# A change to a kernel

A Trainium2 kernel in raw Bass. Each change is traced through the code before it is run; then its result is given, and at the end why.

## The inputs

From the reference program:

~~~python
D_MODEL = 2048
BATCH = 1
SEQ = 256
DEPTH = 1
DEC_BATCH = 8
DEC_SEQ = 8
PAST_LEN = 2048
PAGE_SIZE = 128
D_MIX = 2 * D_MODEL
D_SSM = D_MIX // 2
D_CONV = D_MIX - D_SSM
SSD_HEAD_DIM = 64
SSD_HEADS = D_SSM // SSD_HEAD_DIM
SSD_GROUPS = 4
SSD_REP = SSD_HEADS // SSD_GROUPS
SSD_STATE = 128
SSD_CONV_W = 4
SSD_CHUNK = 128
D_XBC = D_SSM + 2 * SSD_GROUPS * SSD_STATE
CONF_CONV_W = 31
D_FF = 4 * D_MODEL
Z_END = D_SSM
XBC_END = Z_END + D_XBC
DT_END = XBC_END + SSD_HEADS
N_IN = DT_END + 2 * D_CONV
EPS = 1e-6
kernel_name = "hymba_ssd_conformer_sandwich_decoder_step"
_drawn_inputs = setup_inputs
def setup_inputs(seed: int = 0) -> dict:
    key = jax.random.key(seed)
    ks = jax.random.split(key, 24)
    nrm = lambda k, s, sc: jax.random.normal(k, s, jnp.float32) * sc
    dt0 = jnp.exp(jax.random.uniform(ks[8], (DEPTH, SSD_HEADS), jnp.float32) * (math.log(0.1) - math.log(0.001)) + math.log(0.001))
    dt_bias = dt0 + jnp.log(-jnp.expm1(-dt0))
    a_log = jnp.log(jax.random.uniform(ks[9], (DEPTH, SSD_HEADS), jnp.float32, 1.0, 16.0))
    return {
        "x_prompt": nrm(ks[0], (BATCH, SEQ, D_MODEL), 1.0),
        "x_sample": nrm(ks[1], (DEC_BATCH, DEC_SEQ, D_MODEL), 1.0),
        "state_ssm": nrm(ks[2], (DEPTH, DEC_BATCH, SSD_HEADS, SSD_HEAD_DIM, SSD_STATE), 0.3),
        "state_ssd_conv": nrm(ks[3], (DEPTH, DEC_BATCH, SSD_CONV_W - 1, D_XBC), 1.0),
        "state_conformer_conv": nrm(ks[4], (DEPTH, DEC_BATCH, CONF_CONV_W - 1, D_CONV), 0.5),
        "w_in": nrm(ks[5], (DEPTH, D_MODEL, N_IN), D_MODEL ** -0.5),
        "ssd_conv_w": nrm(ks[6], (DEPTH, SSD_CONV_W, D_XBC), SSD_CONV_W ** -0.5),
        "ssd_conv_b": nrm(ks[7], (DEPTH, D_XBC), 0.02),
        "dt_bias": dt_bias,
        "a_log": a_log,
        "d_skip": 1.0 + nrm(ks[10], (DEPTH, SSD_HEADS), 0.1),
        "ssd_norm_w": 1.0 + nrm(ks[11], (DEPTH, D_SSM), 0.05),
        "conf_conv_w": nrm(ks[12], (DEPTH, CONF_CONV_W, D_CONV), CONF_CONV_W ** -0.5),
        "conf_conv_b": nrm(ks[13], (DEPTH, D_CONV), 0.02),
        "conf_norm_w": 1.0 + nrm(ks[14], (DEPTH, D_CONV), 0.05),
        "conf_norm_b": nrm(ks[15], (DEPTH, D_CONV), 0.02),
        "w_out": nrm(ks[16], (DEPTH, D_MIX, D_MODEL), D_MIX ** -0.5),
        "norm_pre_mix": 1.0 + nrm(ks[17], (DEPTH, D_MODEL), 0.05),
        "norm_post_mix": 1.0 + nrm(ks[18], (DEPTH, D_MODEL), 0.05),
        "norm_pre_mlp": 1.0 + nrm(ks[19], (DEPTH, D_MODEL), 0.05),
        "norm_post_mlp": 1.0 + nrm(ks[20], (DEPTH, D_MODEL), 0.05),
        "w_up": nrm(ks[21], (DEPTH, D_MODEL, D_FF), D_MODEL ** -0.5),
        "w_down": nrm(ks[22], (DEPTH, D_FF, D_MODEL), D_FF ** -0.5),
    }
def setup_inputs(seed=0):
    import zlib
    import numpy as np
    out = dict(_drawn_inputs(seed))
    spreads = {}
    factors = {'conf_conv_b': 3.335, 'conf_norm_b': 6.93}
    for name, (base, spread) in spreads.items():
        noise = np.random.default_rng([zlib.crc32(name.encode()), seed]).standard_normal(out[name].shape)
        drawn = base * np.exp(spread * noise) if base else spread * noise
        out[name] = __import__('jax').numpy.asarray(drawn.astype(out[name].dtype))
    for name, factor in factors.items():
        out[name] = (out[name] * factor).astype(out[name].dtype)
    return out
~~~

## The kernel

This version passes the check below. Parts that the changes do not touch are left out, as marked.

~~~python
from contextlib import ExitStack
import numpy as np
import concourse.bass as bass
from concourse import mybir
F32 = mybir.dt.float32
F32R = mybir.dt.float32r
BF16 = mybir.dt.bfloat16
ALU = mybir.AluOpType
ACT = mybir.ActivationFunctionType
ds = bass.ds
P = 128
D = 2048
NT = D // P
SEQ = 256
NB, DS = 8, 8
TOK = SEQ + NB * DS
HEADS, HD, GROUPS, STATE = 32, 64, 4, 128
D_XBC = D + 2 * GROUPS * STATE
NX = D_XBC // P
# ... lines 20 to 24 left out
PEXT = HALO + SEQ
SEXT = HALO + DS
VLEN = PEXT + NB * SEXT
XPEXT = XHALO + SEQ
XSEXT = XHALO + DS
XLEN = XPEXT + NB * XSEXT
VNEW = HALO + NB * DS
XNEW = XHALO + NB * XHALO
# ... lines 33 to 44 left out
class Steps:
    def __init__(self, sem):
        self.sem, self.at, self.made = sem, 0, 0
    def inc(self, ins):
        ins.then_inc(self.sem, 1)
        self.at = self.at + 1
        self.made += 1
        return self.at
    def enter(self, i, first, per):
        self.top, self.per, self.first = self.at, per, first
        self.at = (i - first) * per + self.top
# ... lines 56 to 58 left out
        self.at = self.top + turns * self.per
def build(nc, x_prompt, x_sample, state_ssm, state_ssd_conv, state_conf, w_in, ssd_conv_w, ssd_conv_b,
# ... lines 61 to 63 left out
    with ExitStack() as ctx:
        def sem(name):
            return ctx.enter_context(nc.semaphore(name))
# ... lines 67 to 69 left out
        def place(name, shape, dt=F32, at=None):
            size = int(np.prod(shape[1:])) * (2 if dt == BF16 else 4)
            size = -(-size // 32) * 8
            off = cursor[0] if at is None else at
            if at is None:
                cursor[0] += size
            assert off + size <= 53200, (name, off, size)
            return nc.alloc_sbuf_tensor_at(name, shape, dt, offset=base + 4 * off)
# ... lines 78 to 87 left out
        xb = place("xb", [P, NX, TOK], at=ar + NT * VLEN)
# ... lines 89 to 92 left out
        sst = place("sst", [NB * XHALO, D_XBC], at=ar + 15360)
        pcv = place("pcv", [4 * TAPS, 4, P], at=ar + 18432)
        pvec = place("pvec", [P, P], at=ar + 18944)
        pssd = place("pssd", [(XTAPS + 1) * NX, P], at=ar + 19072)
        pmx0 = place("pmx0", [NT, P], at=ar + 19200)
# ... lines 98 to 104 stand in the diff
        h0t = place("h0t", [P, NB, P], at=sc + 2816)
        pst = place("pst", [P, P], at=sc + 3840)
        s0s = place("s0s", [P, P], at=sc + 3968)
        yoff = place("yoff", [P, 192], at=sc + 4096)
# ... lines 109 to 118 left out
        ident = place("ident", [P, P])
# ... lines 120 to 127 left out
        blk = place("blk", [P, NB])
# ... lines 129 to 134 left out
        sm = cursor[0]
        xs = place("xs", [P, NX, NB * XHALO])
# ... lines 137 to 144 left out
        sqb = [place("sqb0", [P, 4, TOK]), place("sqb1", [P, 4, TOK], at=sm + 640),
               place("sqb2", [P, 4, TOK], at=sm + 1920)]
# ... lines 147 to 151 left out
        hw = place("hw", [HEADS, 8, TOK], at=ar + 18432)
        hst = place("hst", [96, TOK], at=ar + 18432 + 8 * TOK)
        hb = place("hb", [HEADS, 3, TOK], BF16, at=ar + 18432 + 9 * TOK)
        wgt = place("wgt", [P, 2, TOK], at=sm)
# ... lines 156 to 162 stand in the diff
        acc2 = place("acc2", [P, 2, TOK], at=sm + 640)
        rh = place("rh", [P, 2, TOK], at=sm + 1280)
        hs = place("hs", [P, 2, TOK], at=sm + 1920)
        t4 = place("t4", [P, 4, TOK], at=sm + 2560)
        rb2 = place("rb2", [P, TOK], at=sm + 3840)
        q1 = place("q1", [P, TOK], at=sm + 4160)
        q1s = place("q1s", [P, TOK], at=sm + 5440)
        diag = place("diag", [P, 3, P], at=sm + 2560)
        qq = place("qq", [P, TOK], at=sm + 4480)
        sqm = place("sqm", [P, 2, TOK], at=sm + 4800)
        rcol = place("rcol", [P, 4], at=sm + 640 + 640)
        scol = place("scol", [P, 4], at=sm + 640 + 648)
        sqx = place("sqx", [P, NT, TOK], at=ar + NT * VLEN + NX * TOK)
        ps = ctx.enter_context(nc.psum_tensor("ps", [P, 8, 512], F32))
# ... lines 177 to 183 left out
        dve_step, pool_step = sem("dve_step"), sem("pool_step")
# ... lines 185 to 208 left out
            sem("var_root"), sem("cn_done"), sem("silu_done"))
        bt_trans, btok_ready, bm_ready, cb_done = (
            sem("bt_trans"), sem("btok_ready"), sem("bm_ready"), sem("cb_done"))
        xtile_trans, xd_ready, seg_done, exp_done, mixw_done = (
# ... lines 213 to 220 stand in the diff
            sem("y_done"), sem("y_read"), sem("g_done"))
        hout_out, pst_out = sem("hout_out"), sem("pst_out")
        gss_done, gn_mm, gn_root, gn_done = sem("gss_done"), sem("gn_mm"), sem("gn_root"), sem("gn_done")
        gn_kept = sem("gn_kept")
# ... lines 225 to 243 left out
        def v_sample(t, n, lo, hi):
            return vx[:, ds(t, n), PEXT:VLEN].rearrange("p n (b j) -> p n b j", b=NB)[:, :, :, lo:hi]
        def v_sample1(t, lo, hi):
            return vx[:, t, PEXT:VLEN].rearrange("p (b j) -> p b j", b=NB)[:, :, lo:hi]
        def seqs(ap):
            return ap.rearrange("p (b j) -> p b j", b=NB)
# ... lines 250 to 257 left out
        def _(sp):
            sp.dma_start(xn[0:NB * DS, 2, :], x_sample.rearrange("b s d -> (b s) d")).then_inc(x_in[2], 16)
# ... lines 260 to 326 left out
            for k, (g, c) in enumerate(OUT_BLOCKS):
# ... lines 328 to 337 left out
        def _(pool):
            st = Steps(pool_step)
            pool.memset(ident[:], 0.0)
# ... lines 341 to 349 left out
            v = st.inc(pool.memset(blk[:], 1.0))
            pool.wait_ge(pool_step, v)
            for m in (ident, identb):
# ... lines 353 to 358 left out
            third = seqs(mtri[:, SEQ:TOK])
            v = st.inc(pool.affine_select(out=third, in_=third, compare_op=ALU.is_ge, fill=0.0, base=64,
                                          pattern=[[DS, NB], [1, DS]], channel_multiplier=-1))
            pool.wait_ge(pool_step, v)
            pool.affine_select(out=third, in_=third, compare_op=ALU.is_ge, fill=0.0, base=-64,
                               pattern=[[-DS, NB], [0, DS]], channel_multiplier=1)
            for part in range(3):
                v = st.inc(pool.affine_select(out=sel[:], in_=sel[:], compare_op=ALU.not_equal, fill=1.0,
# ... lines 367 to 369 left out
            v = st.inc(pool.affine_select(out=blk[:], in_=blk[:], compare_op=ALU.is_ge, fill=0.0, base=-64,
                                          pattern=[[-DS, NB]], channel_multiplier=1))
            pool.wait_ge(pool_step, v)
            pool.affine_select(out=blk[:], in_=blk[:], compare_op=ALU.is_ge, fill=0.0, base=64 + DS - 1,
                               pattern=[[DS, NB]], channel_multiplier=-1).then_inc(consts, 1)
# ... lines 375 to 387 left out
            def gather_v(i):
# ... lines 389 to 392 left out
                pool.tensor_copy(vst[:, :, 0:HALO], v_prompt(2 * i, 2, SEQ, PEXT))
# ... lines 394 to 396 left out
            def store_v(i):
                pool.wait_ge(vtok_ready, i + 1)
                pool.dma_start(p_cc[0, 0, :, ds(256 * i, 256)], vtok[0:HALO, :]).then_inc(vout, 16)
                pool.dma_start(s_cc[0, :, HALO - DS:HALO, ds(256 * i, 256)], vtok[HALO:VNEW, :]
                               ).then_inc(vout, 16)
            def sum_tile(j):
# ... lines 403 to 405 left out
                pool.tensor_tensor(msum[:, 0:SEQ], msum[:, 0:SEQ], vx[:, j, 0:SEQ], ALU.add)
                st.inc(pool.tensor_tensor(seqs(msum[:, SEQ:TOK]), seqs(msum[:, SEQ:TOK]),
                                          v_sample1(j, 0, DS), ALU.add))
# ... lines 409 to 434 left out
            pool.dma_start(s_cc[0, :, 0:HALO - DS, :], state_conf[0, :, DS:HALO, :]).then_inc(old_rows, 16)
# ... lines 436 to 529 left out
            pool.tensor_tensor(acc2[:, 0, :], acc2[:, 0, :], acc2[:, 1, :], ALU.add).then_inc(acc_done, 1)
# ... lines 531 to 540 left out
            pool.tensor_tensor(acc2[:, 0, :], acc2[:, 0, :], acc2[:, 1, :], ALU.add).then_inc(acc_done, 1)
# ... lines 542 to 545 left out
        def _(act):
# ... lines 547 to 550 left out
            def split(pair, kq, width=256):
# ... lines 552 to 554 left out
                act.activation(whi[:, kq, :, 0:width], raw[:, kq, :, 0:width], ACT.Copy).then_inc(hi_done, 1)
# ... lines 556 to 560 left out
            for r, c in enumerate((2, 0, 1)):
# ... lines 562 to 570 left out
                if r == 0:
                    act.wait_ge(pmx_trans, 1)
                    act.activation(pmx[:], ps[:, 4, 480:480 + NT], ACT.Copy).then_inc(pmx_done, 1)
# ... lines 574 to 586 left out
            def x_keep(t):
                act.activation(xt0[:, t, :], ps[:, 4 + t % 4, 0:TOK], ACT.Copy).then_inc(x_copied, 1)
# ... lines 589 to 608 left out
            def conv_states(batch):
                act.wait_ge(xt_stored, 16)
                act.wait_ge(dt_mm, 1)
                for t in range(2 * batch, 2 * batch + 2):
                    act.wait_ge(cst_trans, t + 1)
                    act.activation(v_sample1(t, 0, HALO), ps[:, 7 - 3 * (t % 2), 0:NB * HALO].rearrange(
                        "p (b j) -> p b j", b=NB), ACT.Copy).then_inc(cst_done, 1)
            def xconv_states(h):
                act.wait_ge(sst_trans, h + 1)
                act.activation(xs[:, 12 * h:12 * h + 12, :], ps[:, 5, 0:288].rearrange("p (t r) -> p t r", t=12),
                               ACT.Copy).then_inc(sst_done, 1)
# ... lines 620 to 642 left out
            def v_rows(i):
# ... lines 644 to 646 left out
                act.activation(vtok[:], ps[0:VNEW, 5, 0:256], ACT.Copy).then_inc(vtok_ready, 1)
            def conv_begin(j):
# ... lines 649 to 651 left out
                act.activation(vacc()[:, 0:SEQ], vx[:, j, k:k + SEQ], ACT.Identity, scale=w, bias=b)
                act.activation(seqs(vacc()[:, SEQ:TOK]), v_sample1(j, k, k + DS), ACT.Identity, scale=w,
# ... lines 654 to 679 left out
            act.activation(par[:, :, R_CONV:R_CONV + TAPS].rearrange("p t r -> p r t"),
                           ps[:, 5, 0:TAPS * NT].rearrange("p (r t) -> p r t", t=NT), ACT.Copy)
            act.activation(par[:, :, R_VEC:NROW].rearrange("p t r -> p r t"),
                           ps[:, 6, 0:P].rearrange("p (r t) -> p r t", t=NT), ACT.Copy)
            act.activation(sw[:].rearrange("p t r -> p r t"),
                           ps[:, 6, P:P + (XTAPS + 1) * NX].rearrange("p (r t) -> p r t", t=NX), ACT.Copy
                           ).then_inc(par_done, 1)
            act.wait_ge(dt_mm, 1)
            act.activation(dsum[:], ps[:, 4, 0:TOK], ACT.Copy).then_inc(dt_copied, 1)
# ... lines 689 to 692 left out
            def xbc_evac(i, p):
# ... lines 694 to 698 left out
                buf = xe[:, p, :, XPEXT:XLEN].rearrange("p n (b j) -> p n b j", b=NB)
                act.activation(buf[:, :, :, 0:XHALO],
                               xs[:, ds(4 * i + 2 * p, 2), :].rearrange("p n (b j) -> p n b j", b=NB), ACT.Copy)
                act.activation(xe[:, p, :, XHALO:XPEXT], ps[:, 2 * p:2 * p + 2, 0:SEQ], ACT.Copy)
                act.activation(buf[:, :, :, XHALO:XSEXT],
                               ps[:, 2 * p:2 * p + 2, SEQ:TOK].rearrange("p n (b j) -> p n b j", b=NB),
                               ACT.Copy).then_inc(read_act, 1)
# ... lines 706 to 711 left out
            def xbc_silu(i, p):
                act.wait_ge(xconv_done, 2 * i + p + 1)
                for n in range(2):
                    t = 4 * i + 2 * p + n
                    act.activation(xb[:, t, 0:SEQ], xacc(n)[:, 0:SEQ], ACT.Silu)
                    last = act.activation(seqs(xb[:, t, SEQ:TOK]), seqs(xacc(n)[:, XPEXT:XLEN])[:, :, 0:DS],
                                          ACT.Silu)
                last.then_inc(xb_done, 1)
            def x_rows(i):
# ... lines 721 to 723 left out
                act.activation(xtok[:], ps[0:XNEW, 5, :], ACT.Copy).then_inc(xtok_ready, 1)
# ... lines 725 to 762 left out
            def square_group(gg):
# ... lines 764 to 767 left out
                act.activation(buf[:, :, 0:SEQ], v_prompt(4 * gg, 4, 0, SEQ), ACT.Square)
                for n in range(4):
                    last = act.activation(seqs(buf[:, n, SEQ:TOK]), v_sample1(4 * gg + n, 0, DS), ACT.Square)
# ... lines 771 to 804 left out
            def store_h(T):
# ... lines 806 to 808 left out
                act.wait_ge(pst_done, T + 1)
                act.dma_start(p_ssm[0, 0].rearrange("(t e) p n -> (e p) t n", e=2)[:, T], pst[:]
# ... lines 811 to 820 left out
            def gate_keep(g):
                act.wait_ge(gn_mm, g + 1)
                act.activation(gss[:, g, :], ps[:, 5, 0:TOK], ACT.Copy).then_inc(gn_kept, 1)
            def gate_root(g):
                act.wait_ge(gn_kept, g + 1)
                act.activation(gss[:, g, :], gss[:, g, :], ACT.Sqrt, bias=eps[:, 0:1], scale=float(GROUPS)
                               ).then_inc(rooted, 1)
            def gate_hi(g):
                act.wait_ge(gn_done, g + 1)
                for t in range(4 * g, 4 * g + 4):
                    act.activation(ghi[:, t, :], zg[:, t, :], ACT.Copy, scale=par[:, t, R_SSD:R_SSD + 1]
                                   ).then_inc(ghi_done, 1)
            def wc(i, final=False):
                for j in range(4):
                    T = 4 * i + j
                    first = isinstance(i, int) and i == 0 and j == 0
# ... lines 837 to 843 stand in the diff
                    else:
                        act.wait_ge(y_done, T)
                    decay(T, 0)
                    act.wait_ge(h0_trans, T + 1)
                    act.activation(h0t[:, 0:4, :], ps[:, 6, :].rearrange("p (b n) -> p b n", b=4), ACT.Copy)
                    act.activation(h0t[:, 4:8, :], ps[:, 7, :].rearrange("p (b n) -> p b n", b=4), ACT.Copy
                                   ).then_inc(h0t_ready, 1)
# ... lines 851 to 856 left out
                    if j == 1 and i >= 1:
                        gate_keep(i - 1)
                    ahead(Q_WC, i, 2 * j + 1)
                    act.wait_ge(ecb_mm, T + 1)
# ... lines 861 to 868 stand in the diff
                        act.wait_ge(weights_used, 4 * (Q_WC + 2 * i + p) + 4)
                        act.activation(mix[:, ds(4 * i + 2 * p, 2), :], gemm_bank(0), ACT.Copy
                                       ).then_inc(read_act, 1)
                    if j == 1 and i >= 1:
# ... lines 873 to 906 left out
            for t in range(NT):
                act.wait_ge(xp_done, t + 1)
                act.activation(ahi[:, t, :], mix[:, t, :], ACT.Copy, scale=par[:, t, R_PREMLP:R_PREMLP + 1]
# ... lines 910 to 916 left out
            def hidden(q, i, p):
# ... lines 918 to 921 left out
                act.activation(hhi[:, ds(4 * i + 2 * p, 2), :], hs[:], ACT.Copy).then_inc(hhi_done, 1)
# ... lines 923 to 927 left out
            def scaled(t):
                act.activation(yw[t // 12][:, t % 12, :], ya[:, t, :], ACT.Copy,
                               scale=par[:, t, R_POSTMLP:R_POSTMLP + 1]).then_inc(yw_done, 1)
            def keep_rows(g):
                act.wait_ge(x1_trans, g + 1)
                act.activation(yo[:, 0:2, 512 * g:512 * g + 512], ps[:, 4:6, :], ACT.Copy)
                rows, col = slice(64 * (g % 2), 64 * (g % 2) + 64), 1024 * (g // 2)
                act.activation(yo[rows, 2, col:col + 512], ps[0:64, 6, :], ACT.Copy).then_inc(x1_rows, 1)
# ... lines 936 to 948 left out
            def down(q, i, last=False):
                for c in range(8):
                    if not (last and c >= 6):
                        ahead(q_down(q), i, c)
                    if c % 4 == 3 and isinstance(q, int) and q == 0:
                        p = c // 4
                        act.wait_ge(weights_used, 4 * (q_down(q) + 2 * i + p) + 4)
                        act.activation(ya[:, ds(4 * i + 2 * p, 2), :], gemm_bank(p), ACT.Copy
# ... lines 957 to 988 left out
            for k, (g, c) in enumerate(OUT_BLOCKS):
                if c == 1:
                    act.wait_ge(out_done, k + 1)
                    act.dma_start(y_prompt[0, P:SEQ, 512 * g:512 * g + 512], yo[:, 1, 512 * g:512 * g + 512]
# ... lines 993 to 1001 left out
        def _(dve):
# ... lines 1003 to 1012 left out
            dve.memset(xn[NB * DS:P, 2, :], 0.0).then_inc(xs_done, 1)
# ... lines 1014 to 1017 left out
            for r, c in enumerate((2, 0, 1)):
                n = P if c < 2 else NB * DS
# ... lines 1020 to 1054 left out
            dve.tensor_copy(pvec[(R_DSKIP - R_VEC) * NT:(R_DSKIP - R_VEC + 1) * NT, :].rearrange("a (h p) -> a h p", p=HD),
                            dsk[(R_DSKIP - R_VEC) * NT:(R_DSKIP - R_VEC + 1) * NT, :].unsqueeze(2).to_broadcast([NT, 2, HD])).then_inc(dsk_done, 1)
            dve.wait_ge(wdt_in, 16)
            dve.tensor_tensor(wdt[:], wdt[:], pmx[:].unsqueeze(2).to_broadcast([P, NT, HEADS]), ALU.mult
                              ).then_inc(wdt_done, 1)
            dve.tensor_tensor(dfold[:], ident[:, 0:2 * HEADS], ident[:, 2 * HEADS:P], ALU.add).then_inc(fold_step, 1)
# ... lines 1061 to 1063 left out
            def chain(ins):
                dve.wait_ge(dve_step, st.inc(ins))
# ... lines 1066 to 1068 left out
            def dt_part(c):
# ... lines 1070 to 1090 left out
                if c == 3:
# ... lines 1092 to 1103 left out
                    dve.tensor_tensor(seqs(hw[:, DL, SEQ:TOK]),
                                      seqs(hw[:, E, SEQ:TOK])[:, :, DS - 1:DS].to_broadcast([HEADS, NB, DS]),
                                      seqs(hw[:, E, SEQ:TOK]), ALU.subtract).then_inc(dt_dve, 1)
# ... lines 1107 to 1125 left out
            def make_v(i):
                dve.wait_ge(weights_used, 8 if isinstance(i, int) and i == 0 else 4 * (Q_GLU + 2 * i + 1) + 4)
                dve.wait_ge(read_act, i + 1)
                dve.tensor_tensor(v_prompt(2 * i, 2, HALO, PEXT), ps[:, 2:4, 0:SEQ], sg[:, :, 0:SEQ], ALU.mult)
                for n in range(2):
                    last = dve.tensor_tensor(v_sample1(2 * i + n, HALO, SEXT), seqs(ps[:, 2 + n, SEQ:TOK]),
                                             seqs(sg[:, n, SEQ:TOK]), ALU.mult)
# ... lines 1133 to 1136 left out
            def conv(j, c):
# ... lines 1138 to 1141 left out
                acc = (vacc()[:, 0:SEQ], seqs(vacc()[:, SEQ:TOK]))
                for k in range(CUTS[c] - 1, CUTS[c + 1] - 1, -1):
                    src = (vx[:, j, k:k + SEQ], v_sample1(j, k, k + DS))
                    for s in range(2):
                        if k < TAPS - 2:
                            dve.wait_ge(dve_step, part_at[s])
                        ins = dve.scalar_tensor_tensor(
                            out=acc[s] if k else src[s], in0=src[s], scalar=par[:, j, R_CONV + k:R_CONV + k + 1],
                            in1=acc[s], op0=ALU.mult, op1=ALU.add)
                        if k == 0 and s == 1:
                            ins.then_inc(conv_turn, 1)
                        else:
                            part_at[s] = st.inc(ins)
# ... lines 1155 to 1175 left out
            def xconv(i, p):
                dve.wait_ge(xacc_begun, 2 * i + p + 1)
                last_at = [0] * 2
                for k in range(XTAPS - 2, -1, -1):
                    for n in range(2):
# ... lines 1181 to 1184 left out
                        ins = dve.scalar_tensor_tensor(out=acc, in0=xe[:, p, n, k:k + XLEN - XHALO],
                                                       scalar=sw[:, t, k:k + 1], in1=acc, op0=ALU.mult,
                                                       op1=ALU.add)
                        if k == 0 and n == 1:
                            ins.then_inc(xconv_done, 1)
                        else:
                            last_at[n] = st.inc(ins)
# ... lines 1192 to 1217 left out
            row_p = row[:, 0:SEQ].unsqueeze(1).to_broadcast([P, 4, SEQ])
            row_s = seqs(row[:, SEQ:TOK]).unsqueeze(1).to_broadcast([P, 4, NB, DS])
            def center(gg):
                v = v_prompt(4 * gg, 4, 0, SEQ)
                dve.tensor_tensor(v, v, row_p, ALU.subtract)
                v = v_sample(4 * gg, 4, 0, DS)
                dve.tensor_tensor(v, v, row_s, ALU.subtract).then_inc(cent_done, 1)
            def normalize(gg):
                dve.wait_ge(weights_used, 4 * (Q_WC - 1) + gg + 1)
                out = cf[:, 4 * gg:4 * gg + 4, :]
                dve.tensor_tensor(out[:, :, 0:SEQ], v_prompt(4 * gg, 4, 0, SEQ), row_p, ALU.mult)
                dve.tensor_tensor(out[:, :, SEQ:TOK].rearrange("p n (b j) -> p n b j", b=NB),
                                  v_sample(4 * gg, 4, 0, DS), row_s, ALU.mult).then_inc(cn_done, 1)
# ... lines 1231 to 1243 left out
            for n in range(3):
# ... lines 1245 to 1247 left out
                dve.tensor_tensor(sqb[0][:], sqb[0][:], sqb[n + 1 if n < 2 else 1][:], ALU.add
                                  ).then_inc(sq_added, 1)
            dve.wait_ge(sq_added, 3)
            dve.tensor_tensor(sqb[0][:, 0:2, :], sqb[0][:, 0:2, :], sqb[0][:, 2:4, :], ALU.add).then_inc(sq_added, 1)
# ... lines 1252 to 1266 left out
            def gate_mult(g):
                dve.wait_ge(gn_root, g + 1)
                dve.tensor_tensor(zg[:, 4 * g:4 * g + 4, :], zg[:, 4 * g:4 * g + 4, :],
                                  gss[:, g, :].unsqueeze(1).to_broadcast([P, 4, TOK]), ALU.mult
# ... lines 1271 to 1277 left out
            def wc(i):
                for j in range(4):
# ... lines 1280 to 1286 left out
                    dve.tensor_tensor(xd[:].rearrange("p c (h d) -> p c h d", h=2), xt3,
                                      tcol[:, :, ds(HEADS + 2 * T, 2)].unsqueeze(3).to_broadcast([P, 3, 2, HD]),
                                      ALU.mult)
                    dve.tensor_tensor(xdd[:].rearrange("p c (h d) -> p c h d", h=2), xt3,
                                      tcol[:, :, ds(2 * HEADS + 2 * T, 2)].unsqueeze(3).to_broadcast([P, 3, 2, HD]),
# ... lines 1292 to 1298 left out
                        conf_act(2)
                    dve.wait_ge(exp_done, 2 * T + 1)
                    dve.tensor_tensor(wgt[:, 0, :], cb, wgt[:, 0, :], ALU.mult).then_inc(mixw_done, 1)
                    if j == 0:
# ... lines 1303 to 1309 stand in the diff
                        gate_lo(i - 2)
                    if j == 2 and i >= 1:
                        gate_scale(i - 1)
                    if j == 3 and i >= 1:
                        gate_mult(i - 1)
                    ahead(Q_WC, i, 0 if first else 2 * j + 1)
                    dve.wait_ge(exp_done, 2 * T + 2)
                    dve.tensor_tensor(wgt[:, 1, :], cb, wgt[:, 1, :], ALU.mult).then_inc(mixw_done, 1)
# ... lines 1318 to 1324 stand in the diff
                        dve.wait_ge(pst_out, 16 * T)
                    for b in range(NB):
                        col = P + DS * b + DS - 1
                        last = dve.scalar_tensor_tensor(
# ... lines 1329 to 1339 stand in the diff
                    dve.wait_ge(dve_step, v2)
                    dve.tensor_tensor(ysum[:, P:TOK], ysum[:, P:TOK], yoff[:], ALU.add).then_inc(y_read, 1)
                    dve.wait_ge(y_read, T + 1)
                    dve.tensor_tensor(zg[:, T, :], ysum[:], zg[:, T, :], ALU.mult).then_inc(g_done, 1)
# ... lines 1344 to 1348 left out
            def first_ws():
# ... lines 1350 to 1360 left out
                for c in range(3):
                    last = dve.tensor_scalar(diag[:, c, :], ident[:], sx[:, c:c + 1], None, ALU.mult)
                last.then_inc(sdiag_done, 1)
                for p in range(2):
                    dve.wait_ge(weights_used, 4 * Q_WS + 7 + p)
                    m = mix[:, 2 * p:2 * p + 2, :]
                    dve.tensor_tensor(m, gemm_bank(p), m, ALU.add).then_inc(read_dve, 1)
            def scale_x(g):
                x = xr[:, 4 * g:4 * g + 4, :]
                dve.tensor_tensor(x, x, ps[:, 5, 0:TOK].unsqueeze(1).to_broadcast([P, 4, TOK]), ALU.mult
                                  ).then_inc(q1s_done, 1)
            def ws(i, last=False, scale_from=None):
                for c in range(8):
# ... lines 1374 to 1376 left out
                    if c % 4 == 3:
# ... lines 1378 to 1380 left out
                        if last and p:
                            for n in range(2):
                                dve.wait_ge(*((mix_tile, 1) if n == 0 else (weights_used, 4 * (Q_WS + 7) + 4)))
                                m = mix[:, NT - 2 + n, :]
                                ins = dve.tensor_tensor(m, ps[:, 2 + n, 0:TOK], m, ALU.add)
                                ins.then_inc(mix_last, 1)
                            dve.sem_inc(read_dve, 1)
                        else:
                            m = mix[:, ds(4 * i + 2 * p, 2), :]
                            dve.tensor_tensor(m, gemm_bank(p), m, ALU.add).then_inc(read_dve, 1)
# ... lines 1391 to 1412 left out
            def x1_sum(t):
                dve.wait_ge(t4_done, t + 1)
                dve.scalar_tensor_tensor(out=mix[:, t, :], in0=mix[:, t, :],
                                         scalar=par[:, t, R_POSTMIX:R_POSTMIX + 1], in1=t4[:, t % 4, :],
                                         op0=ALU.mult, op1=ALU.add).then_inc(xp_done, 1)
# ... lines 1418 to 1430 left out
            for g in range(1, 4):
# ... lines 1432 to 1434 left out
                v = st.inc(dve.tensor_tensor(sqx[:, 0:4, :], sqx[:, 0:4, :], sqx[:, 4 * g:4 * g + 4, :], ALU.add))
# ... lines 1436 to 1441 left out
            v = st.inc(dve.tensor_tensor(qq[:], q1[:], q1[:], ALU.mult))
            dve.wait_ge(dve_step, v)
            dve.wait_ge(rms_mm, 2)
            dve.scalar_tensor_tensor(out=qq[:], in0=qq[:], scalar=EPS, in1=ps[:, 5, 0:TOK], op0=ALU.mult,
                                     op1=ALU.add).then_inc(var2_done, 1)
# ... lines 1447 to 1451 left out
            rbb = rb2[:].unsqueeze(1).to_broadcast([P, 2, TOK])
# ... lines 1453 to 1461 left out
            def rescale(g):
                m = mix[:, 4 * g:4 * g + 4, :]
                dve.tensor_tensor(m, m, q1[:].unsqueeze(1).to_broadcast([P, 4, TOK]), ALU.mult
# ... lines 1465 to 1473 left out
            def down(q, i, last=False):
                for c in range(8):
                    if not (last and c >= 6):
                        ahead(q_down(q), i, c)
                    if c % 4 == 3 and not (isinstance(q, int) and q == 0):
                        p = c // 4
                        if last and p:
                            for n in range(2):
                                dve.wait_ge(tile_used, n + 1)
                                m = ya[:, NT - 2 + n, :]
                                dve.tensor_tensor(m, ps[:, 2 + n, 0:TOK], m, ALU.add).then_inc(last_added, 1)
                                if n == 0:
                                    dve.wait_ge(acc_done, 3)
                                    dve.wait_ge(sqm_done, 3)
                                    dve.tensor_tensor(acc2[:, 0, :], acc2[:, 0, :], sqm[:, 0, :], ALU.add
# ... lines 1489 to 1492 left out
                        dve.tensor_tensor(m, gemm_bank(p), m, ALU.add).then_inc(read_dve, 1)
# ... lines 1494 to 1497 left out
            v = st.inc(dve.reciprocal(q1[:], q1[:]))
# ... lines 1499 to 1516 left out
            for k, (g, c) in enumerate(OUT_BLOCKS):
# ... lines 1518 to 1523 left out
                dve.scalar_tensor_tensor(out=rows_out, in0=ps[:, OUT_BANKS[k % 7], :], scalar=rcol[:, c:c + 1],
                                         in1=rows_out, op0=ALU.mult, op1=ALU.add).then_inc(out_done, 1)
        @block.tensor
        def _(pe):
# ... lines 1528 to 1542 left out
            pe.transpose(ps[:, 4, 480:480 + NT], pmx0[:], ident[0:NT, 0:NT]).then_inc(pmx_trans, 1)
# ... lines 1544 to 1546 left out
            def turn_rows(t, c):
                return pe.transpose(ps[:, 4 + t % 4, c * P:(c + 1) * P], xn[:, c, t * P:(t + 1) * P], ident[:])
# ... lines 1549 to 1600 left out
            for q in range(4):
                pe.transpose(ps[:, 5, 4 * TAPS * q:4 * TAPS * (q + 1)], pcv[:, q, :], ident[0:4 * TAPS, 0:4 * TAPS])
            pe.transpose(ps[:, 6, 0:P], pvec[:], ident[:])
            pe.transpose(ps[:, 6, P:P + (XTAPS + 1) * NX], pssd[:], ident[0:(XTAPS + 1) * NX, 0:(XTAPS + 1) * NX]
# ... lines 1605 to 1617 left out
            def turn_conv_states(batch):
                pe.wait_ge(dt_copied, 1)
                pe.wait_ge(cst_in, 32)
                for t in range(2 * batch, 2 * batch + 2):
                    if t >= 2:
                        pe.wait_ge(cst_done, t - 1)
                    for h in range(2):
                        last = pe.transpose(ps[:, 7 - 3 * (t % 2), h * 120:h * 120 + 120], cst[:, h, t * P:(t + 1) * P],
                                            ident[0:120, 0:120])
                    last.then_inc(cst_trans, 1)
            def turn_xconv_states(h):
# ... lines 1629 to 1632 left out
                for t in range(12):
                    last = pe.transpose(ps[:, 5, t * 24:t * 24 + 24], sst[:, (12 * h + t) * P:(12 * h + t + 1) * P],
                                        ident[0:24, 0:24])
                last.then_inc(sst_trans, 1)
            def turn_dt():
                pe.wait_ge(dt_dve, 3)
                for c, off in enumerate((0, P, TOK - P)):
                    last = pe.transpose(ps[:, 4, c * 96:(c + 1) * 96], hst[:, off:off + P], ident[0:96, 0:96])
                last.then_inc(dt_trans, 1)
            def turn_v(i):
# ... lines 1643 to 1647 left out
                for n in range(2):
                    last = pe.transpose(ps[0:VNEW, 5, n * P:(n + 1) * P], vst[:, n, :], ident[:])
# ... lines 1650 to 1672 left out
            def turn_xw(i):
# ... lines 1674 to 1678 left out
                for p in range(2):
                    for n in range(2):
                        last = pe.transpose(ps[0:XNEW, 5, (2 * p + n) * P:(2 * p + n + 1) * P], xw[:, p, n, :],
                                            ident[:])
# ... lines 1683 to 1719 left out
                z(i)
            z(3, tail=True)
            def scan_front(i, j):
                T = 4 * i + j
# ... lines 1724 to 1738 stand in the diff
                                         start=True, stop=True)
# ... lines 1740 to 1746 stand in the diff
                segment(T, 0, first)
                pe.wait_ge(h0_in[j % 2], 16 * (2 * i + j // 2 + 1))
                if not first:
                    pe.wait_ge(hnew_done, T)
                for b in range(NB):
                    last = pe.transpose(ps[:, 6 + b // 4, (b % 4) * P:(b % 4 + 1) * P], h0[:, j % 2, b, :],
                                        ident[:])
                last.then_inc(h0_trans, 1)
                if j == 1 and i:
                    gate_mean(i - 1)
            def gate_mean(g):
                pe.wait_ge(gss_done, g + 1)
                pe.wait_ge(y_read, 4 * g + 5 if g < 3 else NT)
                pe.matmul(ps[:, 5, 0:TOK], mean1[:], gss[:, g, :], start=True, stop=True).then_inc(gn_mm, 1)
            def segment(T, e, first):
                if not (first and e == 0):
                    pe.wait_ge(exp_done, 2 * T + e)
                pe.matmul(ps[:, 3, 0:TOK], sel[:, ds(2 * T + e, 1)].to_broadcast([P, P]), cum3[:],
# ... lines 1765 to 1772 left out
            def scan_back(i, j):
# ... lines 1774 to 1777 left out
                    pe.wait_ge(ecb_ready, T)
                pe.wait_ge(selt_ready, T + 1)
                pe.wait_ge(mixw_done, 2 * T + 1)
                pe.matmul(ps[:, 2, TOK:512], selt[:].rearrange("p h d -> p (h d)"),
# ... lines 1782 to 1809 stand in the diff
                first = isinstance(i, int) and i == 0
                for j in range(4):
                    p, kq = j // 2, 2 * (j % 2)
                    if first and j < 2:
# ... lines 1814 to 1915 left out
            def quarter(q, last_read):
# ... lines 1917 to 1923 left out
            def turn_x1(g):
# ... lines 1925 to 1927 left out
                for n in range(4):
                    t, cols = 4 * g + n, slice(n * P, (n + 1) * P)
                    pe.transpose(ps[:, 4, cols], mix[:, t, 0:P], ident[:])
                    pe.transpose(ps[:, 5, cols], mix[:, t, P:SEQ], ident[:])
                    last = pe.transpose(ps[0:64, 6, cols], mix[:, t, SEQ:TOK], ident[:])
                last.then_inc(x1_trans, 1)
            quarter(1, lambda p: [(read_act, 43 + p)])
            quarter(2, lambda p: [(read_dve, 15 + p)])
            quarter(3, lambda p: [(read_dve, 23 + p)])
# ... lines 1937 to 1955 left out
            def mean_rows(squares, first, stop):
# ... lines 1957 to 1959 left out
                for h in range(2):
                    last = pe.matmul(ps[64 * h:64 * h + 64, COL_BANKS[2], 0:1], squares[:, SEQ:TOK], mean1[:, 0:1],
                                     start=first, stop=stop)
                return last
            def turn_out(k):
# ... lines 1965 to 1967 left out
                for h in range(2 if c == 2 else 1):
                    for n in range(4):
                        t = 4 * (g + h) + n
                        rows, lo = (slice(0, P), c * P) if c < 2 else (slice(64 * h, 64 * h + 64), SEQ)
                        out = ps[rows, OUT_BANKS[k % 7], n * P:(n + 1) * P]
                        tile = yw[t // 12][:, t % 12, lo:lo + rows.stop - rows.start]
                        if c < 2:
                            last = pe.transpose(out, tile, ident[:])
                        else:
                            last = pe.matmul(out, tile, ident[:], start=True, stop=True)
# ... lines 1978 to 1997 left out
_OUTS = [(1, SEQ, D), (NB, DS, D), (1, 1, HEADS, HD, STATE), (1, 1, XHALO, D_XBC), (1, 1, HALO, D),
         (1, NB, HEADS, HD, STATE), (1, NB, XHALO, D_XBC), (1, NB, HALO, D)]
# ... lines 2000 to 2014 left out
~~~

## The check

Each version is built for the chip and then run in the instruction-level simulator with its race detector on. The run must end, and the outputs must be finite and agree with the reference within bounds. A version can fail by a data race, a semaphore race, a deadlock, NaN or inf, wrong values, a read of memory that it has not written, or a refusal by the build. The simulator fills memory that was never written with NaN and refuses most reads of bytes that still belong to an earlier tile.

## Change 1, to the kernel above

~~~diff
--- before.py
+++ after.py
@@ -98,7 +98,7 @@
         dsk = place("dsk", [P, 2], at=ar + 19328)
         mix = place("mix", [P, NT, TOK], at=ar)
         sc = ar + 5120
-        btok = place("btok", [P, 3, P], at=sc + 640)
+        btok = place("btok", [P, 4, P], at=sc + 512)
         bm = place("bm", [P, NB, P], at=sc + 1024)
         xd = place("xd", [P, 3, P], at=sc + 2048)
         xdd = place("xdd", [P, 3, P], at=sc + 2432)
@@ -156,7 +156,6 @@
         h0 = place("h0", [P, 2, NB, P], at=sm + 640)
         hout = place("hout", [P, NB, P], at=sm + 2688)
         ecb = place("ecb", [P, 192], at=sm + 3712)
-        hts = place("hts", [P, P], at=sm + 3904)
         ysum = place("ysum", [P, TOK], at=sm + 4032)
         gss = place("gss", [P, GROUPS, TOK], at=sm + 4352)
         sq2 = place("sq2", [P, 2, TOK], at=sm)
@@ -213,8 +212,7 @@
             sem("xtile_trans"), sem("xd_ready"), sem("seg_done"), sem("exp_done"),
             sem("mixw_done"))
         h0_in = [sem("h0_in0"), sem("h0_in1")]
-        h0_trans, h0t_ready, pstart_done, hts_ready = (
-            sem("h0_trans"), sem("h0t_ready"), sem("pstart_done"), sem("hts_ready"))
+        h0_trans, h0t_ready, new_done = sem("h0_trans"), sem("h0t_ready"), sem("new_done")
         selt_ready, cb_masked, span_done = sem("selt_ready"), sem("cb_masked"), sem("span_done")
         ecb_mm, ecb_ready, st_done, hnew_done, pst_done, y_done, y_read, g_done = (
             sem("ecb_mm"), sem("ecb_ready"), sem("st_done"), sem("hnew_done"), sem("pst_done"),
@@ -837,7 +835,7 @@
                     ahead(Q_WC, i, 2 * j)
                     if j == 0:
                         act.wait_ge(bt_trans, i + 1)
-                        act.activation(btok[:], ps[:, 4, 0:384].rearrange("p (c n) -> p c n", c=3), ACT.Copy
+                        act.activation(btok[:], ps[:, 4, :].rearrange("p (c n) -> p c n", c=4), ACT.Copy
                                        ).then_inc(btok_ready, 1)
                     if first:
                         conf_silu(3)
@@ -861,8 +859,6 @@
                     if not first:
                         act.wait_ge(y_read, T)
                     act.activation(ecb[:], ps[:, 2, TOK:512], ACT.Copy).then_inc(ecb_ready, 1)
-                    act.wait_ge(pstart_done, T + 1)
-                    act.activation(hts[:], ps[:, 4, 384:512], ACT.Copy).then_inc(hts_ready, 1)
                     decay(T, 1)
                     if j % 2:
                         p = j // 2
@@ -1303,7 +1299,7 @@
                         dve.wait_ge(btok_ready, i + 1)
                         if not first:
                             dve.wait_ge(st_done, 4 * i)
-                        dve.tensor_tensor(bm[:], btok[:, 2, :].unsqueeze(1).to_broadcast([P, NB, P]),
+                        dve.tensor_tensor(bm[:], btok[:, 3, :].unsqueeze(1).to_broadcast([P, NB, P]),
                                           blk[:].unsqueeze(2).to_broadcast([P, NB, P]), ALU.mult
                                           ).then_inc(bm_ready, 1)
                     if j == 1 and i >= 2:
@@ -1318,7 +1314,7 @@
                     if first:
                         conf_act(3)
                         ahead(Q_WC, i, 1)
-                    dve.wait_ge(st_done, T + 1)
+                    dve.wait_ge(new_done, T + 1)
                     dve.wait_ge(ecb_ready, T + 1)
                     if not first:
                         dve.wait_ge(hout_out, 16 * T)
@@ -1329,11 +1325,12 @@
                             out=hout[:, b, :], in0=h0[:, j % 2, b, :], scalar=ecb[:, col:col + 1],
                             in1=ps[:, 6 + b // 4, (b % 4) * P:(b % 4 + 1) * P], op0=ALU.mult, op1=ALU.add)
                     last.then_inc(hnew_done, 1)
+                    dve.wait_ge(st_done, T + 1)
                     v = st.inc(dve.tensor_scalar(s0s[:], ps[:, 4, 0:P], ecb[:, P - 1:P], None, ALU.mult))
                     dve.wait_ge(dve_step, v)
-                    dve.tensor_tensor(pst[:], ps[:, 4, P:2 * P], s0s[:], ALU.add).then_inc(pst_done, 1)
+                    dve.tensor_tensor(pst[:], ps[:, 4, TOK:TOK + P], s0s[:], ALU.add).then_inc(pst_done, 1)
+                    v1 = st.inc(dve.tensor_tensor(yoff[:], ps[:, 4, P:TOK], ecb[:], ALU.mult))
                     dve.wait_ge(y_done, T + 1)
-                    v1 = st.inc(dve.tensor_tensor(yoff[:], ps[:, 5, TOK:512], ecb[:], ALU.mult))
                     v2 = st.inc(dve.scalar_tensor_tensor(
                         out=ysum[:], in0=xb[:, T, :], scalar=par[:, T, R_DSKIP:R_DSKIP + 1],
                         in1=ps[:, 5, 0:TOK], op0=ALU.mult, op1=ALU.add))
@@ -1724,15 +1721,15 @@
                 first = isinstance(i, int) and i == 0 and j == 0
                 if j == 0:
                     if not first:
-                        pe.wait_ge(pst_done, T)
-                        pe.wait_ge(hts_ready, T)
+                        pe.wait_ge(y_read, T)
                         pe.wait_ge(mixw_done, 2 * T)
                     else:
                         pe.wait_ge(cn_done, 4)
                         pe.wait_ge(read_act, 28)
-                    for c, off in enumerate((0, P, TOK - P)):
-                        last = pe.transpose(ps[:, 4, c * P:(c + 1) * P], xb[:, NT + i, off:off + P], ident[:])
-                    last.then_inc(bt_trans, 1)
+                    for c, off in ((0, 0), (2, P), (3, TOK - P)):
+                        pe.transpose(ps[:, 4, c * P:(c + 1) * P], xb[:, NT + i, off:off + P], ident[:])
+                    pe.matmul(ps[:, 4, P:2 * P], xb[:, NT + i, 0:P], xb[:, NT + GROUPS + i, P:SEQ],
+                              start=True, stop=True).then_inc(bt_trans, 1)
                     for c, off in enumerate((0, P, TOK - P)):
                         hi = min((c + 1) * P, TOK)
                         last = pe.matmul(ps[:, 2, c * P:hi], xb[:, NT + i, off:off + P], xb[:, NT + GROUPS + i, c * P:hi],
@@ -1740,7 +1737,7 @@
                     last.then_inc(cb_done, 1)
                     pe.wait_ge(btok_ready, i + 1)
                 else:
-                    pe.wait_ge(pst_done, T)
+                    pe.wait_ge(y_read, T)
                 for c, off in enumerate((0, P, TOK - P)):
                     last = pe.transpose(ps[:, 4, c * P:(c + 1) * P], xb[:, T, off:off + P], ident[:])
                 last.then_inc(xtile_trans, 1)
@@ -1782,28 +1779,24 @@
                           ecum3[:, P:TOK], start=True, stop=True).then_inc(ecb_mm, 1)
                 pe.wait_ge(xd_ready, T + 1)
                 pe.wait_ge(btok_ready, i + 1)
-                pe.matmul(ps[:, 4, 384:512], btok[:, 0, :], xdd[:, 0, :], start=True, stop=True
-                          ).then_inc(pstart_done, 1)
-                if not first:
-                    pe.wait_ge(y_read, T)
                 if j == 1 and i:
                     pe.wait_ge(gn_kept, i)
                 pe.wait_ge(h0t_ready, T + 1)
                 pe.wait_ge(bm_ready, i + 1)
                 for h in range(2):
                     own_rows = slice(64 + 32 * h, 96 + 32 * h)
-                    pe.matmul(ps[:, 6 + h, :], xdd[own_rows, 2, :], bm[own_rows, 4 * h:4 * h + 4, :],
-                              start=True, stop=True)
-                pe.wait_ge(hts_ready, T + 1)
-                pe.matmul(ps[:, 5, TOK:448], hts[:], xb[:, NT + GROUPS + i, P:SEQ], start=True, stop=True)
-                for c in range(2):
-                    last = pe.matmul(ps[:, 4, c * P:(c + 1) * P], xdd[:, c, :], btok[:, c, :], start=True, stop=True)
-                last.then_inc(st_done, 1)
+                    last = pe.matmul(ps[:, 6 + h, :], xdd[own_rows, 2, :], bm[own_rows, 4 * h:4 * h + 4, :],
+                                     start=True, stop=True)
+                last.then_inc(new_done, 1)
+                pe.matmul(ps[:, 4, 0:SEQ], xdd[:, 0, :], btok[:, 0:2, :].rearrange("p c n -> p (c n)"),
+                          start=True, stop=True)
                 for b in range(NB):
                     for e in range(4):
                         quarter = slice(e * P // 4, (e + 1) * P // 4)
-                        pe.matmul(ps[quarter, 5, 448 + DS * b:456 + DS * b], h0t[:, b, quarter],
+                        pe.matmul(ps[quarter, 4, SEQ + DS * b:SEQ + DS * (b + 1)], h0t[:, b, quarter],
                                   xb[:, NT + GROUPS + i, SEQ + DS * b:SEQ + DS * (b + 1)], start=True, stop=True)
+                pe.matmul(ps[:, 4, TOK:TOK + P], xdd[:, 1, :], btok[:, 2, :], start=True, stop=True
+                          ).then_inc(st_done, 1)
                 pe.wait_ge(mixw_done, 2 * T + 2)
                 within().then_inc(y_done, 1)
             def wc(i):
~~~

### Trace

1. Diff in order.
- `btok` grows from 3 to 4 slots of 128 and moves from sc+640 to sc+512.
- `hts` is dropped. Semaphores `pstart_done` and `hts_ready` go and `new_done` comes.
- ACT copies all 512 columns of bank 4 into `btok`, and its `hts` copy and `pstart_done` wait go.
- DVE builds `bm` from slot 3, waits `new_done` before `hout` and `st_done` before `s0s`. It reads `pst` from bank 4 columns 320:448 and `yoff` from bank 4 columns 128:320, before `y_done`.
- PE `scan_front` waits `y_read` T in place of `pst_done`/`hts_ready`, and adds a B·C product in bank 4 columns 128:256.
- PE `scan_back` loses the early state matmul, the `y_read` wait and the `hts` matmul. The state and off-diagonal outputs now share bank 4.

2. Space. `btok` holds 4·128 = 512 words, sc+512 to sc+1024, and `bm` starts at sc+1024, so they abut. The new words are sc+512..640. sc is ar+5120 and `mix` ends at ar+16·320 = ar+5120. `xd`, `xdd`, `h0t` follow at 2048, 2432, 2816. Lines 109-118 may place something in sc+0..640 and are not shown, so that part is undecided.

3. Does `btok` overwrite a live `vx`? VLEN = 30+256+8·38 = 590. ar+5632 falls in tile 9 (5310..5900), and the old start ar+5760 was also in tile 9. The first write waits `bt_trans` 1, which PE gives after `pe.wait_ge(cn_done, 4)`, meaning all four normalize groups have read `vx`. That wait closes it for the new words.

4. Values in `btok`. Transposes fill slots 0, 2 and 3 from xb offsets 0, 128 and 192. Slot 1 is `matmul(B[:,0:128], C[:,128:256])`, giving G[s,t] = B_s·C_t over state. Columns 0:128, 128:256, 256:384 and 384:512 are all written, so the full-bank copy reads nothing unwritten. The increment sits on the matmul, the last of the four, and matmuls complete in program order. Per the Trainium skill's PSUM page, a `start=True` clears has_written bits and not data, so slots 0, 2 and 3 survive. Nothing accumulates here.

5. Is the algebra the same? Old: hts = B0ᵀ-side times xdd0, shape [n, hd], then htsᵀ·C1. New: xdd0ᵀ·G = sum over s of xdd[s,hd]·(B_s·C_t), the same sum reassociated. `ps[:,4,0:SEQ]` from `btok[:,0:2,:]` has N = 256: columns 0:128 are the chunk 0 state, 128:256 the chunk 1 off term. Chunk 1 state uses slot 2 and lands in 320:448. DVE reads 0:128, 320:448 and 128:320, matching. The sample columns are SEQ+8b, b=0..7, so 256:320. `yoff` multiplies 192 columns by `ecb`, with the 128 prompt columns first and the 64 sample columns last, as before.

6. Samples: slot 3 covers tokens 192..319, whose rows 64..127 are the sample tokens. `bm` takes slot 3, and `own_rows` are 64:96 and 96:128. The old slot 2 held the same transpose. Agreement holds.

7. Operands. The output of N=256 fp32 is 1 KiB, inside one bank. Quarter outputs start at partitions 0, 32, 64, 96. Their flags clear bits of bank 4 in that quadrant, yet columns 0:256 are finished data and the last matmul overwrites 320:448. DVE ops take one PSUM tensor each (`s0s`, `pst`, `yoff`, `ysum`). All are legal.

8. Does the new `y_read` wait deadlock? For T=1, `scan_front` waits `y_read` 1. The former wait `pst_done` 1 needed `st_done` 1 from `scan_back` of T=0, so back(0) precedes front(1) on PE. Back(0) ends with `within().then_inc(y_done, 1)`. DVE then does `ysum`, waits its own step, and raises `y_read` to 1 with no further PE need. For T=4 and T=15 the counts are 4 and 15, one per T. It can be met.

9. Order inside `scan_back`. PE waits h0t_ready T+1, bm_ready i+1, then issues `new_done`, bank 4 work and `st_done` without a further wait, then `mixw_done` 2T+2. DVE gives mixw 2T+2 before waiting `new_done` T+1. ACT gives `ecb_ready` after `ecb_mm`, issued earlier by PE, and `y_read` T, already met. ACT no longer needs `pstart_done`. No cycle appears.

10. Bank 4 reuse. Who reads before each write? The transposes of xb T are read by DVE for `xd`/`xdd`. PE waits `xd_ready` T+1 before writing 0:256. ACT's `btok` read is closed by `btok_ready` i+1 before the x transposes. DVE's reads of `s0s`, `pst` and `yoff` come after `st_done` T+1, on the last bank 4 matmul. The next front waits `y_read` T+1. That increment is on a later DVE instruction in a strict FIFO queue, behind the wait for v2, and v1 counts before v2. After st_done PE writes bank 5 only in the printed lines.

11. Removed waits. `hts_ready` T also implied that ACT had read `ecb` out of bank 2 before the j=0 C·B matmuls. Now `y_read` T follows DVE's `ecb_ready` T wait, so the read is ordered. The removed `y_read` T in `scan_back` guarded bank 5, and front now waits it for every T≥1. At j=1 `gn_kept` i remains before `within`. For T=0, bank 4 still has `cn_done` 4, and PE still waits on ACT through `h0t_ready`.

12. Banks 6 and 7: new-state matmuls follow `h0t_ready` T+1. DVE reads after `new_done` T+1. The next h0 transposes wait `hnew_done` T. `bm` rewrite at i waits `st_done` 4i, and st_done follows the `bm` matmuls in PE order. `btok` rewrite waits `bt_trans` i+1, issued after all old reads of `btok` by PE. DVE's old read of slot 3 precedes `bm_ready` i, which PE waited.

13. SBUF reuse on DVE. `yoff` at T+1 is written after DVE waited `y_read` T+1, so its reader is complete. `pst` is rewritten after `pst_out` 16T, `hout` after `hout_out` 16T. `ecb` is rewritten by ACT after `y_read` T, and all its DVE readers precede that. `wgt[:,1,:]` is guarded by ACT's `y_done` T, since j≥1 and later groups take that branch. Exit from T=15: `gate_mean(3)` waits `y_read` NT; the first bank 4 use after the scan is left out.

14. Weighing. No printed line gives a failure. The riskiest new access is DVE's `yoff` read from bank 4, closed by `st_done` T+1 before it and `pe.wait_ge(y_read, T)` after. What remains open is an unseen tenant of sc+512..640 and the unseen first bank 4 use after the scan. The forecast is that the version passes.

Verdict before the run: it passes the check (chance of passing: 84 in 100).

### Result

The version passed the check. It also gave the right result on a Trainium2 chip.

## Why change 1 passed

A near version failed with a data race:

~~~text
PsumBankConflict: PSUM bank conflict (core 0): DVE READ(ps) and the earlier PE WRITE(ps) both use PSUM bank 4, partitions 0-31, and nothing orders them: the earlier instruction is PE instruction #3768 and engine DVE is only synchronized with PE instructions through #3739.
Prior Instruction I-10329 :  PE Matmult out=[dt.float32@ps_set+2360:[[4096, 32], [1, 8]]] in=[dt.float32@xb_56_set+6712:[[7680, 128], [1, 8]], dt.float32@h0t_72_set+896:[[1024, 128], [1, 32]]] start_tensor_calc=True stop_tensor_calc=True tile_size=(128, 32) tile_position=(0, 0) 
[cut]
~~~

From that version to this one (the hunks that bear on the fault; 2 others are left out):

~~~diff
--- before.py
+++ after.py
@@ -1326,9 +1326,10 @@
                             in1=ps[:, 6 + b // 4, (b % 4) * P:(b % 4 + 1) * P], op0=ALU.mult, op1=ALU.add)
                     last.then_inc(hnew_done, 1)
+                    dve.wait_ge(st_done, T + 1)
                     v = st.inc(dve.tensor_scalar(s0s[:], ps[:, 4, 0:P], ecb[:, P - 1:P], None, ALU.mult))
                     dve.wait_ge(dve_step, v)
                     dve.tensor_tensor(pst[:], ps[:, 4, TOK:TOK + P], s0s[:], ALU.add).then_inc(pst_done, 1)
+                    v1 = st.inc(dve.tensor_tensor(yoff[:], ps[:, 4, P:TOK], ecb[:], ALU.mult))
                     dve.wait_ge(y_done, T + 1)
-                    v1 = st.inc(dve.tensor_tensor(yoff[:], ps[:, 4, P:TOK], ecb[:], ALU.mult))
                     v2 = st.inc(dve.scalar_tensor_tensor(
                         out=ysum[:], in0=xb[:, T, :], scalar=par[:, T, R_DSKIP:R_DSKIP + 1],
@@ -1785,9 +1786,9 @@
                 for h in range(2):
                     own_rows = slice(64 + 32 * h, 96 + 32 * h)
-                    pe.matmul(ps[:, 6 + h, :], xdd[own_rows, 2, :], bm[own_rows, 4 * h:4 * h + 4, :],
-                              start=True, stop=True)
-                pe.matmul(ps[:, 4, 0:SEQ], xdd[:, 0, :], btok[:, 0:2, :].rearrange("p c n -> p (c n)"), start=True, stop=True)
-                pe.matmul(ps[:, 4, TOK:TOK + P], xdd[:, 1, :], btok[:, 2, :], start=True, stop=True
-                          ).then_inc(st_done, 1)
+                    last = pe.matmul(ps[:, 6 + h, :], xdd[own_rows, 2, :], bm[own_rows, 4 * h:4 * h + 4, :],
+                                     start=True, stop=True)
+                last.then_inc(new_done, 1)
+                pe.matmul(ps[:, 4, 0:SEQ], xdd[:, 0, :], btok[:, 0:2, :].rearrange("p c n -> p (c n)"),
+                          start=True, stop=True)
                 for b in range(NB):
                     for e in range(4):
@@ -1795,4 +1796,6 @@
                         pe.matmul(ps[quarter, 4, SEQ + DS * b:SEQ + DS * (b + 1)], h0t[:, b, quarter],
                                   xb[:, NT + GROUPS + i, SEQ + DS * b:SEQ + DS * (b + 1)], start=True, stop=True)
+                pe.matmul(ps[:, 4, TOK:TOK + P], xdd[:, 1, :], btok[:, 2, :], start=True, stop=True
+                          ).then_inc(st_done, 1)
                 pe.wait_ge(mixw_done, 2 * T + 2)
                 within().then_inc(y_done, 1)
~~~

The easiest break was bank 4, which now holds the chunk 0 state and chunk 1 term (0:256), the sample terms (256:320) and the chunk 1 state (320:448). DVE reads it as soon as `dve.wait_ge(st_done, T + 1)` passes, so `st_done` must cover this round's last PE write there, for example by sitting on it or on a later matmul. Here it sits on the `TOK:TOK + P` matmul, after all 32 quarter matmuls. The Trainium skill's TensorE page says matmuls complete in program order, so one increment on the last covers them all.

In the near version the same matmul carried `st_done` but stood before the quarter loop. The message's PE write is at +2360 = 4·512 + 256 + 8·7, tile position (0, 0): b=7, e=0, the 29th quarter matmul. DVE was ordered only through #3739, and 3768 − 3739 = 29, so #3739 is likely the `st_done` matmul. The DVE read is likely `s0s` or `pst`; `yoff` then followed `y_done`. Their columns differ from the written ones, but the Trainium skill's PSUM page makes bank × quadrant the unit of conflict.

Moving `yoff` ahead of `y_done` is safe for the same reason. In the other direction, `pe.wait_ge(y_read, T)` holds the next round's bank 4 writes behind DVE's reads.

The trace in hindsight. The forecast was right. Step 10 decided it: `st_done` T+1 is "on the last bank 4 matmul" and the next front waits `y_read`; step 14 names that same risk and line. The passing check settles step 2's doubt about sc+512..640 and step 13's about bank 4 after the scan, as far as the simulator's race detector sees; the reported chip run gave the right result. Step 10's "bank 5 only" after `st_done` rests on left-out lines, since the body of `within` is not printed, and step 3 relies on a `vx` placement that is not printed.

To carry over. When more PE outputs are packed into one PSUM bank, check that the wait releasing another engine's read covers the last matmul into that bank × quadrant, for example through a semaphore on that matmul or on a later matmul, unless a wait holds the remaining matmuls behind that read; this applies even if the columns read were finished earlier.
